# A change to a kernel

A Trainium2 kernel in raw Bass. Each change is traced through the code before it is run; then its result is given, and at the end why.

## The inputs

From the reference program:

~~~python
D_MODEL = 1024
BATCH = 1
SEQ = 256
DEPTH = 1
D_MIX = 512
N_BRANCH = 3
GLA_HEADS = 4
GLA_DK = 64
GLA_DV = 128
GLA_RANK = 16
GLA_TAU = 16.0
GLA_CHUNK = 64
POOL_WINDOWS = (2, 4, 8, 16)
POOL_GROUPS = 4
POOL_GC = D_MIX // POOL_GROUPS
MOBA_HEADS = 8
MOBA_DH = D_MIX // MOBA_HEADS
MOBA_BLOCK = 256
MOBA_TOPK = 3
MOBA_QBLOCK = 128
D_FF = -(-8 * D_MODEL // (3 * 256)) * 256
EPS = 1e-6
NEG = -1e30
IN_SIZES = (GLA_HEADS * GLA_DK, GLA_HEADS * GLA_DK, GLA_HEADS * GLA_DV, GLA_RANK,
            GLA_HEADS * GLA_DV, D_MIX, D_MIX, D_MIX, D_MIX, N_BRANCH * D_MODEL)
D_IN = sum(IN_SIZES)
D_FF_2 = 2816
HEAD_DIM = 64
NSA_HEADS = 8
NSA_KV_GROUPS = 2
NSA_HPG = NSA_HEADS // NSA_KV_GROUPS
CMP_BLOCK = 32
CMP_STRIDE = 16
CMP_HIDDEN = 256
SEL_BLOCK = 64
SEL_TOP_N = 16
SEL_Q_BLOCK = 64
WINDOW = 512
WIN_Q_BLOCK = 128
FOX_HEADS = 8
FOX_Q_BLOCK = 128
MEM_LEN = 256
MEM_HEADS = 4
MEM_HEAD_DIM = D_MODEL // MEM_HEADS
NUM_BUCKETS = 32
MAX_DISTANCE = 128
RMS_EPS = 1e-6
def setup_inputs(seed=0):
    out = dict(first_inputs(seed))
    for name, value in second_inputs(seed + 1).items():
        if name != "x":
            out[name + "_2"] = value
    return out
def setup_inputs(seed=0):
    import zlib
    import numpy as np
    out = dict(_drawn_inputs(seed))
    spreads = {}
    factors = {'gla_b_g': 2.933,
     'ffn1_norm_2': 8.0,
     'mix_norm_2': 8.0,
     'cmp_pos_k_2': 8.0,
     'cmp_pos_v_2': 3.42,
     'mem_q_norm_2': 8.0,
     'mem_kv_norm_2': 8.0,
     'ffn2_norm_2': 23.991,
     'final_norm_2': 8.378}
    for name, (base, spread) in spreads.items():
        noise = np.random.default_rng([zlib.crc32(name.encode()), seed]).standard_normal(out[name].shape)
        drawn = base * np.exp(spread * noise) if base else spread * noise
        out[name] = __import__('jax').numpy.asarray(drawn.astype(out[name].dtype))
    for name, factor in factors.items():
        out[name] = (out[name] * factor).astype(out[name].dtype)
    return out
~~~

## The kernel

This version passes the check below. Parts that the changes do not touch are left out, as marked.

~~~python
import itertools
from contextlib import ExitStack
import numpy as np
import concourse.bass as bass
from concourse import mybir
F32 = mybir.dt.float32
F32R = mybir.dt.float32r
U8 = mybir.dt.uint8
ALU = mybir.AluOpType
ACT = mybir.ActivationFunctionType
AX = mybir.AxisListType.X
NEG = -1e30
EPS = 1e-6
T = 256
D = 1024
FF = 2816
UNIT = 1024
# ... lines 18 to 72 left out
    units, chunks, at, held = [], {}, 0, []
    for name, weight, cols, rows in weight_chunks():
        n = len(cols) * (2 if isinstance(weight, tuple) else 1)
        kt = min(rows // 128, max(1, UNIT // n))
# ... lines 77 to 82 left out
        for name, k0, k, n in itertools.chain(*held):
# ... lines 84 to 89 left out
C_ID, C_CM, C_INV, C_ROW, C_RST = 0, 128, 512, 576, 577
# ... lines 91 to 130 left out
    def did(self, *key):
        self.n += 1
        if Signal.counting:
            self.value[key] = self.n
        assert self.value[key] == self.n, (self.sem.name, key)
        return self.sem, 1
    def at(self, *key):
        return self.sem, self.value.get(key, 0) if Signal.counting else self.value[key]
# ... lines 139 to 141 left out
    def at(self):
        return self.sem, 16 * self.times
# ... lines 144 to 146 left out
    def wait_ge(self, sem, value):
        if self.seen.get(sem.name, 0) < value:
            self.seen[sem.name] = value
            self.e.wait_ge(sem, value)
# ... lines 151 to 158 left out
        self.tiles, self.sem_full, self.sem_out, self.where = tiles, full, out, {}
# ... lines 160 to 162 left out
    def take(self, ring, *key):
        first, n = (0, 4) if ring == "big" else (4, 4)
        b = first + self.turn[ring] % n
        self.turn[ring] += 1
        self.uses[b] += 1
        self.where[key] = (b, self.uses[b])
        return self.tiles[b]
    def tile(self, *key):
        return self.tiles[self.where.get(key, (4, 1))[0]]
    def empty(self, *key):
        b, n = self.where[key]
        return self.sem_out[b], n - 1
# ... lines 175 to 177 left out
    def filled(self, *key):
        return self.sem_full[self.where[key][0]], 1
    def out(self, *key):
        b, n = self.where.get(key, (4, 0))
        return self.sem_out[b], n
    def emptied(self, *key):
        return self.sem_out[self.where.get(key, (4, 0))[0]], 1
class Split:
    def __init__(self, hi, lo, first, ready, second=None):
        self.hi, self.lo, self.first, self.ready, self.second = hi, lo, first, ready, second
    def of(self, f, n):
        hi, lo, first = self.second if self.second and f >= 4 else (self.hi, self.lo, self.first)
        return hi[:, first + f:first + f + n, :], lo[:, first + f:first + f + n, :]
# ... lines 191 to 194 left out
PRODUCTS = {"qk": ("b", "n0"), "g1": ("s", "n0"), "gv": ("a", "n0"), "gr": ("a", "n0"), "pu": ("b", "n0"),
# ... lines 196 to 221 left out
def order(chunks, n_units):
    left, split = {}, [0]
# ... lines 224 to 241 left out
        left[name] = STEPS[name]
# ... lines 243 to 371 left out
def build(nc, io):
    with ExitStack() as ctx:
        def sem(name):
            return ctx.enter_context(nc.semaphore(name))
        ctx.enter_context(nc.sbuf_tensor("slab", [128, ROOM // 4], F32))
# ... lines 377 to 400 left out
        row = fix.new("row", [128, D])
        sm = fix.new("sm", [128, 392])
        stat = fix.new("stat", [128, 64])
        junk = fix.new("junk", [128, 512])
        expo = fix.new("expo", [128, 8])
# ... lines 406 to 410 left out
        ident = cst[:, C_ID:C_ID + 128]
# ... lines 412 to 460 left out
        xe = ff.new("xe", [128, 2, D], off=arena)
        xrow = ff.new("xrow", [128, 2, 512], off=late)
        assert ff.off <= late
        m2 = Region("m2_", arena)
# ... lines 465 to 474 left out
        y2 = m2.new("y", [128, 2, D])
# ... lines 476 to 508 left out
        wide = nc.dram_tensor("wide", [128, 4096], F32).ap()
# ... lines 510 to 518 left out
        def small(stage, n, *key):
            if key not in small_at:
                small_at[key] = small_top[stage]
                small_top[stage] += n
                assert small_top[stage] <= (64 if stage == "all" else 392)
            return sm[:, small_at[key]:small_at[key] + n]
# ... lines 525 to 531 left out
        ps = Banks(banks, [sem(f"bank{i}_full") for i in range(8)], [sem(f"bank{i}_out") for i in range(8)])
# ... lines 533 to 538 left out
        w_hi, w_lo, used = signal("weights_upper"), signal("weights_lower"), signal("unit_multiplied")
        x_hi, x_lo, x_new = signal("features_upper"), signal("features_lower"), signal("x_updated")
        squared, sums, root_v, root = signal("squares"), signal("sums_of_squares"), signal("root_var"), signal("root")
        polish, diag_v, wide_r = signal("root_polish"), signal("root_diagonal"), signal("root_across")
        ones_set, expo_set, warm = signal("ones_set"), signal("exponent_set"), signal("first_table")
        gated = signal("gates_mixed")
# ... lines 545 to 554 left out
        end_v, end_a = signal("end_products"), signal("end_scaled")
        half_done = signal("last_product_first_tokens")
        land = {n: Landing(sem("l_" + n)) for n in (
            "raw0", "xT0", "xT1", "xT2", "xT3", "memT", "x0", "x1", "ident", "cst", "cols", "msk", "wg2", "wpl", "gnw", "row", "alibi", "row2", "pos0", "pos1", "hot",
            "tbl", "w2k0", "w2k1", "w2v", "mem", "decays", "dec", "scr", "wide", "rel0", "rel1", "row3", "ck_out",
            "cv_out", "ck", "cv")}
        land["kvx"] = Landing(sem("l_kvx"), 2)
        land.update({f"w1{i}": Landing(sem(f"l_w1{i}"), 4) for i in range(2)})
        units, chunks, _ = unit_plan()
        plan = list(order(chunks, len(units)))
        ends = {name: chunks[name][-1] for name in chunks}
# ... lines 566 to 593 left out
        norms = [Norm(i, f"n{i}", memx if i == 4 else x) for i in range(7)]
# ... lines 595 to 597 left out
        def x_at(i, n, t):
            return ps.out(f"{SUMMED[i]}{n}", t) if i in SUMMED else x_new.at(i, n, t)
# ... lines 600 to 630 left out
        FEATURES = {"moba": "yc", "fox": "ofox", "win": "onsa"}
# ... lines 632 to 659 left out
        def tensor(q):
            e = q.e
            ps.restart()
            def unit(name, j, u):
                kind, of = PRODUCTS[name]
                xs, ids = parts[of], chunks[name]
                _, kt, n, k0 = units[u]
                hi = slot(whi, u)[:, 0:kt * n].rearrange("p (k n) -> p k n", n=n)
                lo = slot(wlo, u)[:, 0:kt * n].rearrange("p (k n) -> p k n", n=n)
                n_out = {"a": 2, "b": n // 256, "s": 1}[kind]
                if j == 0:
                    for i in range(n_out):
                        ps.take("big", name, i)
                        q.wait_ge(*ps.empty(name, i))
                out = [ps.tile(name, i) for i in range(n_out)]
                first, last = j == 0, j == len(ids) - 1
                if u < NFIRST:
                    for k in range(kt):
                        q.wait_ge(*xs.ready(k0 + k))
                        q.wait_ge(*w_lo.at(u, k))
                        for f in range(n // 128):
                            o = out[f // 2][:, 256 * (f % 2):256 * (f % 2) + 256]
                            c = slice(128 * f, 128 * f + 128)
                            e.matmul(o, hi[:, k, c], xs.h(k0 + k), start=first and k == 0 and f % 2 == 0, stop=False,
                                     skip_group_check=True)
                            e.matmul(o, lo[:, k, c], xs.h(k0 + k), start=False, stop=False, skip_group_check=True)
                            r = e.matmul(o, hi[:, k, c], xs.l(k0 + k), start=False, stop=last and k == kt - 1,
                                         skip_group_check=True)
                    r.then_inc(*used.did(u))
                    return
                for k in range(kt):
                    q.wait_ge(*xs.ready(k0 + k))
                q.wait_ge(*w_lo.at(u, 0))
                if name == "f2dn1" and j >= len(ids) - 2:
                    last_units(j, len(ids) - 1, u, kt, n, k0, out, xs)
                elif kind == "a":
                    for k in range(kt):
                        for t in range(2):
                            o = out[t][:, 0:n]
                            xh = xs.h(k0 + k)[:, t * 128:t * 128 + 128]
                            xl = xs.l(k0 + k)[:, t * 128:t * 128 + 128]
                            e.matmul(o, xh, hi[:, k, :], start=first and k == 0, stop=False)
                            e.matmul(o, xh, lo[:, k, :], start=False, stop=False)
                            r = e.matmul(o, xl, hi[:, k, :], start=False, stop=last and k == kt - 1)
                elif kind == "b":
                    for f in range(n // 128):
                        o = out[f // 2][:, 256 * (f % 2):256 * (f % 2) + 256]
                        c = slice(128 * f, 128 * f + 128)
                        for k in range(kt):
                            e.matmul(o, hi[:, k, c], xs.h(k0 + k), start=first and k == 0 and f % 2 == 0, stop=False,
                                     skip_group_check=True)
                            e.matmul(o, lo[:, k, c], xs.h(k0 + k), start=False, stop=False, skip_group_check=True)
                            r = e.matmul(o, hi[:, k, c], xs.l(k0 + k), start=False, stop=last and k == kt - 1,
                                         skip_group_check=True)
                else:
                    o = out[0][0:n, 0:T]
                    for k in range(kt):
                        e.matmul(o, hi[:, k, :], xs.h(k), start=k == 0, stop=False)
                        e.matmul(o, lo[:, k, :], xs.h(k), start=False, stop=False)
                        r = e.matmul(o, hi[:, k, :], xs.l(k), start=False, stop=k == kt - 1)
# ... lines 720 to 741 stand in the diff
                    s = ps.take("small", "x", tag, (f0 + f) // 2)
                    q.wait_ge(*ps.empty("x", tag, (f0 + f) // 2))
                    for i in range(2):
                        for t in range(2):
# ... lines 746 to 751 stand in the diff
            def across(i):
                q.wait_ge(*ones_set.at())
                q.wait_ge(*diag_v.at(i))
                s = ps.take("small", "across", i)
                q.wait_ge(*ps.empty("across", i))
                for t in range(2):
                    r = e.matmul(s[:, 128 * t:128 * t + 128], ones[:, :], diag[:, t, :], start=True, stop=True)
                r.then_inc(*ps.filled("across", i))
# ... lines 760 to 763 left out
            def gla():
                s = ps.take("small", "gla_logits")
                q.wait_ge(*ps.empty("gla_logits"))
# ... lines 767 to 771 left out
                r.then_inc(*ps.filled("gla_logits"))
                for _ in range(6):
                    yield
                for pr in range(2):
                    for _ in range(4):
                        yield
                    for pair in range(4):
                        ss = [ps.take("small", "gla_level", 2 * pr + par, pair) for par in range(2)]
                        for par in range(2):
                            q.wait_ge(*ps.empty("gla_level", 2 * pr + par, pair))
                        q.wait_ge(*gla_v.at("scaled", pr, pair // 2))
                        for i in range(4):
                            lv, w = 2 * pair + i // 2, slice(128 * (i % 2), 128 * (i % 2) + 128)
                            for par in range(2):
                                pa = slice(64 * par, 64 * par + 64)
                                kk, qq = ((lKQ[pa, lv, w], lKQ[pa, lv, w]) if lv < 7
                                          else (gqk[pa, pr, w], gqk[pa, 2 + pr, w]))
                                r = e.matmul(ss[par][:, 128 * i:128 * i + 128], kk, qq, start=True, stop=True)
                                if i == 3:
                                    r.then_inc(*ps.filled("gla_level", 2 * pr + par, pair))
                        if pair < 3:
                            yield
                    for par in range(2):
                        pa, h = slice(64 * par, 64 * par + 64), 2 * pr + par
                        s = ps.take("small", "gla_cross", h)
                        q.wait_ge(*ps.empty("gla_cross", h))
                        e.matmul(s[:, 0:128], lKQ[pa, 7, 0:128], lKQ[pa, 7, 128:256], start=True,
                                 stop=True).then_inc(*ps.filled("gla_cross", h))
                yield
                yield
                for j in range(2):
                    s = ps.take("small", "gla_values", j)
                    q.wait_ge(*ps.empty("gla_values", j))
# ... lines 805 to 831 left out
            def scores_of(name, pair, qb, score, ready):
                L = 128 * (qb + 1)
                ss = [ps.take("small", name, "scores", qb, g) for g, _ in pair]
# ... lines 835 to 844 left out
            def together(name, score, value, ready, values_ready):
# ... lines 846 to 854 left out
                def values(qb):
# ... lines 856 to 860 left out
                    for f in range(4):
                        for k in range(qb + 1):
                            for half_ in range(2):
                                h = 2 * f + half_
                                r = e.matmul(s[64 * half_:64 * half_ + 64, 128 * f:128 * f + 128], value(h, k),
                                             PTs[qb][:, h * (qb + 1) + k, :], start=f == 0 and k == 0, stop=k == qb,
                                             skip_group_check=True, tile_position=(0, 64 * half_))
# ... lines 868 to 907 left out
            def cmp():
# ... lines 909 to 950 left out
                ss = [ps.take("small", "cmp", "scores", i) for i in range(2)]
# ... lines 952 to 1020 left out
            def gf_tokens():
                yield
                s = ps.take("small", "gf_tokens")
                q.wait_ge(*ps.empty("gf_tokens"))
# ... lines 1025 to 1027 left out
                r.then_inc(*ps.filled("gf_tokens"))
            def mem_head(h):
                s = ps.take("small", "mem", "scores", h)
                q.wait_ge(*ps.empty("mem", "scores", h))
# ... lines 1032 to 1037 left out
                r.then_inc(*ps.filled("mem", "scores", h))
                yield
                yield
                s = ps.take("small", "mem", "turned", h)
                q.wait_ge(*ps.empty("mem", "turned", h))
                q.wait_ge(*normed.at("mem", h))
                for i in range(4):
                    r = e.transpose(s[:, 128 * i:128 * i + 128], cP[:, i // 2, h, 128 * (i % 2):128 * (i % 2) + 128], ident)
                r.then_inc(*ps.filled("mem", "turned", h))
                yield
                s = ps.take("small", "x", "co", h)
                q.wait_ge(*ps.empty("x", "co", h))
                q.wait_ge(*ps.out("mem", "turned", h))
                q.wait_ge(*land["cv"].at())
                for f in range(2):
                    c = slice(256 * h + 128 * f, 256 * h + 128 * f + 128)
# ... lines 1054 to 1056 left out
                r.then_inc(*ps.filled("x", "co", h))
            def first(i):
                for t in range(2):
                    q.wait_ge(*x_at(i, 0, t))
                half(i, 0)
            def second(i):
                for t in range(2):
                    q.wait_ge(*x_at(i, 1, t))
                half(i, 1)
                yield from rest(i)
            def begin():
                q.wait_ge(*ones_set.at())
                for _ in range(20):
                    e.matmul(banks[7][:, 0:128], ones[:, :], ones[:, :], start=True, stop=True)
            def mixed_half(n):
                for t in range(2):
# ... lines 1073 to 1085 stand in the diff
                tasks={"gla": gla, "pool": pool, "moba": moba, "fox": fox, "cmp": cmp, "sel": lambda: selected(0, "sel"),
                       "win": lambda: selected(1, "win"), "rel": rel_bias,
                       "memory": memory, "gf_tokens": gf_tokens, **{f"mem{h}": lambda h=h: mem_head(h) for h in range(4)},
                       "mixed_first": later(lambda: mixed_half(0), 2),
                       "mixed_second": later(lambda: mixed_half(1)),
                       "y_first": once(lambda: y_half(0)), "y_second": once(lambda: y_half(1)),
                       "rest0": lambda: rest(0), "rest1": lambda: rest(1), "rest2": lambda: rest(2),
                       "first3": once(lambda: first(3)), "first5": once(lambda: first(5)), "first6": once(lambda: first(6)),
                       "second3": lambda: second(3), "second5": lambda: second(5), "second6": lambda: second(6)})
        def scalar(q):
            e = q.e
            def split(u):
                if u >= NSPL:
                    q.wait_ge(*used.at(u - NSPL))
# ... lines 1100 to 1105 left out
            def upper(tag, f0, n, scale=None):
                for f in range(f0, f0 + n, 2):
                    hi, _ = parts[tag].of(f, 2)
# ... lines 1109 to 1114 left out
                    if scale is None:
                        e.activation(hi, p2, ACT.Copy).then_inc(*x_hi.did(tag, f // 2))
                    else:
                        q.wait_ge(*land["cols"].at())
                        e.activation(hi[:, 0, :], p2[:, 0, :], ACT.Identity, scale=col(scale, f))
                        e.activation(hi[:, 1, :], p2[:, 1, :], ACT.Identity,
                                     scale=col(scale, f + 1)).then_inc(*x_hi.did(tag, f // 2))
            def half(i, n):
                upper(norms[i].dst, 4 * n, 4, norms[i].name)
            def square(out, in_, accum, *key):
                if squared.n:
                    q.wait_ge(squared.sem, squared.n)
                e.activation(out, in_, ACT.Square, accum_out=accum).then_inc(*squared.did(*key))
# ... lines 1128 to 1131 left out
            def rows_out(name, out):
                m = norm_of(name)
                for t in range(2):
                    o = out[:, t, :]
                    q.wait_ge(*used.at(ends[name]))
                    q.wait_ge(*root.at(m.i))
                    e.activation(o, ps.tile(name, t)[:, 0:o.shape[-1]], ACT.Identity,
                                 scale=m.r[:, t:t + 1]).then_inc(*ps.emptied(name, t))
            def sigmoids(name, out):
                m = norm_of(name)
                for t in range(2):
                    q.wait_ge(*used.at(ends[name]))
# ... lines 1144 to 1155 left out
            def out_rms(i, name, n):
                ss = small("all", 4, "rms", i, "ss")
                for t in range(2):
                    q.wait_ge(*used.at(ends[name]))
                    square(junk[:, :], ps.tile(name, t)[:, :], ss[:, 2 * n + t:2 * n + t + 1], "rms", i, n, t)
# ... lines 1161 to 1169 left out
            def gla():
# ... lines 1171 to 1199 left out
                for j in range(2):
                    s, ss = ps.tile("gla_values", j), small("m1", 4, "gla_ss", j)
# ... lines 1202 to 1229 left out
            def together(name):
                Ps, PTs = PB2[name]
                def softmax_of(qb, heads, *key):
                    nm, total = stat_of(name, "minus", qb), stat_of(name, "sums", qb)
# ... lines 1234 to 1240 left out
                    e.activation(PTs[qb][:, b:b + 4, :], ps.tile(name, "turned", qb, b)[:, :].rearrange("p (i t) -> p i t", i=4),
                                 ACT.Copy).then_inc(*ps.emptied(name, "turned", qb, b))
                def upper_of(qb):
                    if name in FEATURES:
                        w = slice(128 * qb, 128 * qb + 128)
                        if name == "win":
                            src = onsa[:, :, w]
                            q.wait_ge(*ps.out("win", "values", qb))
                        else:
                            src = ps.tile(name, "values", qb)[:, :].rearrange("p (f t) -> p f t", f=4)
                            q.wait_ge(*ps.full(name, "values", qb))
                        hi, _ = parts[FEATURES[name]].of(0, 4)
# ... lines 1253 to 1305 left out
            def gf_tokens():
                yield
                q.wait_ge(*ps.full("gf_tokens"))
                e.activation(gf[:, :, :], ps.tile("gf_tokens")[:, 0:64].rearrange("p (t c) -> p t c", t=2),
                             ACT.Sigmoid).then_inc(*ps.emptied("gf_tokens"))
            def mem_head(h):
                s, mx, total = ps.tile("mem", "scores", h), small("m2", 2, "mem", "peak", h), small("m2", 2, "mem", "sums", h)
                q.wait_ge(*mem_v.at("peak", h))
                for qb in range(2):
                    r = e.activation(cP[:, qb, h, :], s[:, 256 * qb:256 * qb + 256], ACT.Exp, bias=mx[:, qb:qb + 1],
                                     accum_out=total[:, qb:qb + 1])
# ... lines 1317 to 1319 left out
                q.wait_ge(*ps.full("mem", "turned", h))
                e.activation(cPT[:, h, :, :], ps.tile("mem", "turned", h)[:, :].rearrange("p (i t) -> p i t", i=4),
                             ACT.Copy).then_inc(*ps.emptied("mem", "turned", h))
                yield
                upper("co", 2 * h, 2)
            def first(i):
                half(i, 0)
                yield
                for t in range(2):
                    q.wait_ge(*x_at(i, 0, t))
                squares(i, 0)
            def second(i):
                half(i, 1)
                for t in range(2):
                    q.wait_ge(*x_at(i, 1, t))
# ... lines 1335 to 1337 left out
            def new(i, n):
                half(i, n)
                if n:
                    for n in range(2):
                        for t in range(2):
                            q.wait_ge(*x_at(i, n, t))
                        squares(i, n)
            def begin():
                q.wait_ge(*ones_set.at())
                e.activation(junk[:, 0:1], ones[:, 0:1], ACT.Copy).then_inc(*warm.did())
            def squares0(n):
                q.wait_ge(*warm.at())
# ... lines 1350 to 1356 stand in the diff
            def end_first():
                yield
# ... lines 1359 to 1366 stand in the diff
                    q.wait_ge(*used.at(chunks["f2dn1"][-3]))
                    e.activation(xe[:, t, 0:512], xrow[:, t, :], ACT.Identity,
                                 scale=small("all", 1, "end", "r", t)).then_inc(*end_a.did(t))
                q.wait_ge(*end_a.at(1))
                e.dma_start(io["out"].rearrange("a (k p) d -> p (a k) d", p=128)[:, 1, 0:512], xe[:, 1, 0:512]).then_inc(s_out, 16)
            e.dma_start(cols[:, :], io["cols"]).then_inc(land["cols"].sem, 16)
            ended = {"gv": lambda: rows_out("gv", gv), "gr": out_gr, "mv": lambda: rows_out("mv", mv),
# ... lines 1374 to 1386 left out
            run(q, split=split, end=ended,
                do={"begin": begin, **{f"quarter0_{n}": lambda n=n: upper("n0", 2 * n, 2, norms[0].name) for n in range(4)},
                    **{f"squares0_{n}": lambda n=n: squares0(n) for n in range(2)},
                    **{f"new{i}_{n}": lambda i=i, n=n: new(i, n) for i in (1, 2) for n in range(2)},
                    "end": end},
# ... lines 1392 to 1397 left out
        def vector(q):
# ... lines 1399 to 1404 left out
            def lower(tag, f0, n, scale=None):
                for f in range(f0, f0 + n, 2):
                    p2 = (given[tag][0][:, f:f + 2, :] if tag in given
                          else ps.tile("x", tag, f // 2)[:, :].rearrange("p (i t) -> p i t", i=2))
                    hi, lo = parts[tag].of(f, 2)
# ... lines 1410 to 1417 left out
                    r.then_inc(*(x_lo.did(tag, f // 2) if tag in given else ps.emptied("x", tag, f // 2)))
            def half(i, n):
                lower(norms[i].dst, 4 * n, 4, norms[i].name)
            def rstd(y, n, stage, *key):
                v, w = small(stage, n, "rstd", "v", *key), small(stage, n, "rstd", "w", *key)
                q.wait_ge(*root_v.at("power", *key))
                e.tensor_tensor(w, v, y, ALU.mult).then_inc(*polish.did(1, *key))
# ... lines 1425 to 1504 left out
            def sum_of(i):
                ss, s2, r = (small("all", n, "rms", i, w) for n, w in ((4, "ss"), (2, "s2"), (2, "r")))
                e.tensor_tensor(s2, ss[:, 0:2], ss[:, 2:4], ALU.add).then_inc(*sums.did("rms", i))
                rstd(r, 2, "all", "rms", i)
                for n in range(2):
                    for t in range(2):
                        xx, ff_ = x[:, t, 512 * n:512 * n + 512], fb[i][:, t, 512 * n:512 * n + 512]
# ... lines 1512 to 1515 left out
            def out_sum(i, name, n, factor):
                for t in range(2):
                    xx = x[:, t, 512 * n:512 * n + 512]
# ... lines 1519 to 1627 left out
                    e.tensor_tensor(g4, tmp, g4, ALU.mult).then_inc(*gla_v.did("gated", j))
# ... lines 1629 to 1660 left out
            def together(name, ready):
                Ps, PTs = PB2[name]
                def peaks(qb, n, part, *key):
                    L = 128 * (qb + 1)
# ... lines 1665 to 1702 left out
                    e.tensor_copy(PTs[qb][:, b:b + 4, :], ps.tile(name, "turned", qb, b)[:, :].rearrange("p (i t) -> p i t", i=4)
                                  ).then_inc(*ps.emptied(name, "turned", qb, b))
# ... lines 1705 to 1713 left out
                def lower_of(qb, src, signal_, first_):
                    w, tag = slice(128 * qb, 128 * qb + 128), FEATURES[name]
                    hi, lo = parts[tag].of(0, 4)
# ... lines 1717 to 1753 left out
            def cmp():
# ... lines 1755 to 1789 left out
                for qb, n in enumerate((7, 15)):
                    total, rec, cc = (small("m2", 8, "cmp", w, qb) for w in ("sums", "inverse", "gate"))
# ... lines 1792 to 1844 left out
            def out_kv():
                e.tensor_reduce(folding[:, :], ident.rearrange("p (g c) -> p c g", g=4), AX, ALU.add).then_inc(*nsa_v.did("folding"))
                for i in range(2):
                    e.memset(R[i][:, :, 30:32], 0.0)
                q.wait_ge(*used.at(ends["kv"]))
                q.wait_ge(*ps.out("across", 3))
                e.tensor_tensor(kvs[:, :, :], ps.tile("kv", 0)[:, :].rearrange("p (i t) -> p i t", i=2), norms[3].wide(),
                                ALU.mult).then_inc(*ps.emptied("kv", 0))
            def rows_of(i, swapped):
                if swapped:
                    q.wait_ge(*land["kvx"].at())
                else:
                    q.wait_ge(*ps.out("kv", 0))
                    q.wait_ge(*ps.out("pos"))
                for g in range(2):
                    half_ = 1 - g if swapped else g
                    pa = slice(64 * half_, 64 * half_ + 64)
                    src = (kvx if swapped else kvs)[pa, i, half_:half_ + 1]
                    windows = bass.AP(tensor=src.tensor, offset=src.offset, ap=[list(src.ap[0]), [2, 16], [16, 15]])
# ... lines 1864 to 1866 left out
            def out_ksw():
                p2 = ps.tile("ksw", 0)[:, :].rearrange("p (i t) -> p i t", i=2)
                q.wait_ge(*used.at(ends["ksw"]))
                q.wait_ge(*ps.out("across", 3))
                e.tensor_tensor(ksw[:, :, :], p2, norms[3].wide(), ALU.mult).then_inc(*ps.emptied("ksw", 0))
            def mem_head(h):
                mx, total, rec = (small("m2", 2, "mem", w, h) for w in ("peak", "sums", "inverse"))
# ... lines 1874 to 1877 left out
                e.tensor_scalar(mx, mx, -1.0, None, ALU.mult).then_inc(*mem_v.did("peak", h))
                yield
                q.wait_ge(*mem_a.at("exp", h))
                e.reciprocal(rec, total).then_inc(*ps.emptied("mem", "scores", h))
                q.wait_ge(*ps.out("mem", "scores", h))
                e.tensor_tensor(cP[:, :, h, :], cP[:, :, h, :], spread(rec, 256), ALU.mult).then_inc(*normed.did("mem", h))
# ... lines 1884 to 1886 left out
            def first(i):
                half(i, 0)
            def second(i):
                half(i, 1)
                yield from rest(i)
            def begin():
                e.memset(ones[:, :], 1.0).then_inc(*ones_set.did())
            def end_first():
                yield
                for t in range(2):
                    q.wait_ge(*x_at(7, 0, t))
# ... lines 1898 to 1933 stand in the diff
                     "qn": lambda: kept("qn", qn, 0.125), "ksw": out_ksw}
            for n in range(2):
                for i in range(3):
                    ended[f"br{i}{n}"] = lambda i=i, n=n: out_mixed(
                        f"br{i}{n}", i, n, "m", gates, mixed, mtmp, i - 1 if i else None)
                for i in (1, 0):
                    ended[f"up{i}{n}"] = lambda i=i, n=n: out_mixed(f"up{i}{n}", i, n, "y", gg, y2, ytmp, None if i else 1)
# ... lines 1941 to 1953 left out
            run(q, split=split, end=ended,
                do={"begin": begin, **{f"quarter0_{n}": lambda n=n: lower("n0", 2 * n, 2, norms[0].name) for n in range(4)},
                    "sum0": lambda: sum_of(0), "sum1": lambda: sum_of(1),
                    **{f"new{i}_{n}": lambda i=i, n=n: half(i, n) for i in (1, 2) for n in range(2)},
                    "end": end},
# ... lines 1959 to 1964 left out
        def gpsimd(q):
            e = q.e
            def power(y, total, n, mean, stage, *key):
                v = small(stage, n, "rstd", "v", *key)
                e.tensor_scalar(v, total, mean, EPS, ALU.mult, ALU.add).then_inc(*root_v.did("var", *key))
                q.wait_ge(*root_v.at("var", *key))
                q.wait_ge(*expo_set.at())
                e.tensor_tensor(y, v, expo[:, 0:n], ALU.pow).then_inc(*root_v.did("power", *key))
            def rest(i):
                q.wait_ge(*sums.at(i))
# ... lines 1975 to 1977 left out
            def rms(i):
                q.wait_ge(*sums.at("rms", i))
# ... lines 1980 to 1993 left out
            def pool():
                for i in range(2):
                    q.wait_ge(*ps.out("pu", i))
                q.wait_ge(*gla_v.at("gated", 1))
# ... lines 1998 to 2012 left out
                for g in range(4):
                    r = e.tensor_tensor(inv[:, 16 * g:16 * g + 16], (t1, t2)[g % 2][:, g, 16:32],
                                        cst[:, C_INV + 16 * g:C_INV + 16 * g + 16], ALU.mult)
# ... lines 2016 to 2024 left out
            def decay():
                for _ in range(2):
                    yield
                q.wait_ge(*land["dec"].at())
                mask = cst[:, C_CM:C_CM + 128].unsqueeze(1).to_broadcast([128, 8, 128])
                e.tensor_tensor(dec0[:, :, :], dec[:, :, 0:128], mask, ALU.add)
# ... lines 2031 to 2039 stand in the diff
                       "rest2": lambda: rest(2), "second3": lambda: second(3), "second5": lambda: second(5),
                       "second6": lambda: second(6)})
        def sync(q):
            e = q.e
            def load(name, out, in_):
                e.dma_start(out, in_).then_inc(land[name].sem, 16)
            def fetch(u):
                if u < len(units):
                    off, k, n, _ = units[u]
                    src = bass.AP(tensor=io["wflat"].tensor, offset=off, ap=[[k * n, 128], [1, k * n]])
                    e.dma_start(raw[u % NRAW][:, 0:k * n], src).then_inc(s_raw[u % NRAW], 16)
# ... lines 2051 to 2059 left out
            def x_is_new(i):
                for n in range(2):
                    for t in range(2):
                        q.wait_ge(*x_at(i, n, t))
            def row2():
                x_is_new(1)
                load("row2", row[:, :], bcast(io["norm_ffn_post"], D))
            def mixer2():
                q.wait_ge(*land["ck_out"].at())
                q.wait_ge(*land["cv_out"].at())
                for i, n in enumerate(("cmp_pos_k_2", "cmp_pos_v_2")):
# ... lines 2071 to 2076 left out
            def decay():
# ... lines 2078 to 2081 left out
                q.wait_ge(*used.at(ends["f1dn1"]))
# ... lines 2083 to 2085 left out
            def rel_bias():
# ... lines 2087 to 2096 left out
                for qb in range(2):
                    L = 128 * (qb + 1)
                    src = bass.AP(tensor=wide.tensor, offset=255 - 128 * qb, ap=[[4095, 128], [512, 8], [1, L]])
# ... lines 2100 to 2106 left out
            def load_w1():
                yield
                for i, n in enumerate(("cmp_k_w1_2", "cmp_v_w1_2")):
                    src = io[n].rearrange("a (i p) h -> p (a i) h", p=128)
# ... lines 2111 to 2144 left out
            def end():
# ... lines 2146 to 2153 left out
            for i in range(4):
# ... lines 2155 to 2159 left out
                for c, sem in enumerate((land["raw0"].sem, s_raw[0])):
                    src = bass.AP(tensor=io["wflat"].tensor, offset=off + n * c, ap=[[2 * n, 128], [1, n]])
# ... lines 2162 to 2175 left out
        block = ctx.enter_context(nc.Block())
# ... lines 2177 to 2193 left out
def lay_out(inputs):
    arrays = {n: np.ascontiguousarray(inputs[n]) for n in _RAW}
    units, chunks, total = unit_plan()
    flat = np.empty(total, np.float32)
    for name, weight, cols, rows in weight_chunks():
        ws = weight if isinstance(weight, tuple) else (weight,)
        w = np.concatenate([np.asarray(inputs[n])[0][:, cols] for n in ws], 1)
        for u in chunks[name]:
            off, k, n, k0 = units[u]
# ... lines 2203 to 2217 left out
def kernel(**inputs):
# ... lines 2219 to 2222 left out
    io = {n[3:]: nc.dram_tensor(n, a.shape, mybir.dt.from_np(a.dtype), kind="ExternalInput").ap()
          for n, a in arrays.items()}
    io["out"] = nc.dram_tensor("out", (1, T, D), F32, kind="ExternalOutput").ap()
# ... lines 2226 to 2228 left out
~~~

## The check

Each version is built for the chip and then run in the instruction-level simulator with its race detector on. The run must end, and the outputs must be finite and agree with the reference within bounds. A version can fail by a data race, a semaphore race, a deadlock, NaN or inf, wrong values, a read of memory that it has not written, or a refusal by the build. The simulator fills memory that was never written with NaN and refuses most reads of bytes that still belong to an earlier tile. The race detector takes semaphore waits and drains, with what follows from them, as order. Queue order serves between TensorE's matmuls and transposes, except in the row-tile case below; on another engine it does not order a compute instruction's write after an earlier compute instruction's read, whatever the distance. It also counts as data races, when nothing orders them, two engines on one PSUM bank and 32-partition quadrant, reads included; two matmuls from different row tiles of one tiling mode into one bank and quadrant; and two Pool instructions in which different Q7 cores both read or both write the same 16 partitions, the cores being counted from each operand's start partition. A wait on an engine's compute instruction covers its earlier compute instructions. Most reads of SBUF or PSUM bytes last written under another tensor's name are refused, padding included.

## Change 1, to the kernel above

~~~diff
--- before.py
+++ after.py
@@ -720,22 +720,25 @@
                 if name != "f2dn1" or j < len(ids) - 2:
                     r.then_inc(*used.did(u))
             def last_units(j, last, u, kt, n, k0, out, xs):
-                def of(v, kv, t):
+                def of(v, kv, t, c):
                     h = slot(whi, v)[:, 0:kt * n].rearrange("p (k n) -> p k n", n=n)
                     l = slot(wlo, v)[:, 0:kt * n].rearrange("p (k n) -> p k n", n=n)
                     for k in range(kt):
-                        o = out[t][:, 0:n]
+                        o = out[t][:, c]
                         xh = xs.h(kv + k)[:, t * 128:t * 128 + 128]
                         xl = xs.l(kv + k)[:, t * 128:t * 128 + 128]
-                        e.matmul(o, xh, h[:, k, :], start=False, stop=False)
-                        e.matmul(o, xh, l[:, k, :], start=False, stop=False)
-                        r = e.matmul(o, xl, h[:, k, :], start=False, stop=v == u and j == last and k == kt - 1)
+                        e.matmul(o, xh, h[:, k, c], start=False, stop=False, skip_group_check=c.start > 0)
+                        e.matmul(o, xh, l[:, k, c], start=False, stop=False, skip_group_check=c.start > 0)
+                        r = e.matmul(o, xl, h[:, k, c], start=False, stop=v == u and j == last and k == kt - 1,
+                                     skip_group_check=c.start > 0)
                     return r
-                r = of(u, k0, 0)
+                r = of(u, k0, 0, slice(0, n))
                 if j == last:
-                    r.then_inc(*half_done.did())
-                    of(u - 1, k0 - kt, 1).then_inc(*used.did(u - 1))
-                    of(u, k0, 1).then_inc(*used.did(u))
+                    r.then_inc(*half_done.did("block"))
+                    of(u - 1, k0 - kt, 1, slice(0, n // 2))
+                    of(u, k0, 1, slice(0, n // 2)).then_inc(*half_done.did("columns"))
+                    of(u - 1, k0 - kt, 1, slice(n // 2, n)).then_inc(*used.did(u - 1))
+                    of(u, k0, 1, slice(n // 2, n)).then_inc(*used.did(u))
             def turned(tag, f0, n, src):
                 q.wait_ge(*land["ident"].at())
                 for f in range(0, n, 2):
@@ -746,6 +749,20 @@
                             r = e.transpose(s[:, 256 * i + 128 * t:256 * i + 128 * t + 128],
                                             src(t)[:, 128 * (f + i):128 * (f + i) + 128], ident)
                     r.then_inc(*ps.filled("x", tag, (f0 + f) // 2))
+            def turned_blocks(tag, f0, src, stands):
+                q.wait_ge(*land["ident"].at())
+                tiles = [ps.take("small", "x", tag, f0 // 2 + b) for b in range(2)]
+                for b in range(2):
+                    q.wait_ge(*ps.empty("x", tag, f0 // 2 + b))
+                for t in range(2):
+                    q.wait_ge(*stands(t))
+                    for b in range(2):
+                        for i in range(2):
+                            f = 2 * b + i
+                            r = e.transpose(tiles[b][:, 256 * i + 128 * t:256 * i + 128 * t + 128],
+                                            src(t)[:, 128 * f:128 * f + 128], ident)
+                        if t:
+                            r.then_inc(*ps.filled("x", tag, f0 // 2 + b))
             def half(i, n):
                 m = norms[i]
                 turned(m.dst, 4 * n, 4, lambda t: m.src[:, t, 512 * n:512 * n + 512])
@@ -1073,13 +1090,10 @@
                     q.wait_ge(*gated.at("m", 2, n, t))
                 turned("mixed", 4 * n, 4, lambda t: mixed[:, t, 512 * n:512 * n + 512])
             def y_half(n):
-                for t in range(2):
-                    q.wait_ge(*gated.at("y", 0, n, t))
-                turned("y", 4 * n, 4, lambda t: y2[:, t, 512 * n:512 * n + 512])
+                turned_blocks("y", 4 * n, lambda t: y2[:, t, 512 * n:512 * n + 512], lambda t: gated.at("y", 0, n, t))
             def new(i, n):
-                for t in range(2):
-                    q.wait_ge(*x_at(i, n, t))
-                half(i, n)
+                turned_blocks(norms[i].dst, 4 * n, lambda t: norms[i].src[:, t, 512 * n:512 * n + 512],
+                              lambda t: x_at(i, n, t))
             run(q, unit=unit,
                 do={"begin": begin,
                     **{f"new{i}_{n}": lambda i=i, n=n: new(i, n) for i in (1, 2) for n in range(2)}},
@@ -1350,7 +1364,7 @@
                 for t in range(2):
                     q.wait_ge(*land[f"x{t}"].at())
                 squares(0, n)
-            es = small("all", 4, "end", "ss")
+            es = small("m2", 5, "end", "ss")
             def last_square(n, t):
                 q.wait_ge(*x_at(7, n, t))
                 square(junk[:, :], x[:, t, 512 * n:512 * n + 512], es[:, 2 * n + t:2 * n + t + 1], "end", n, t)
@@ -1359,8 +1373,11 @@
                 for t in range(2):
                     last_square(0, t)
             def end():
-                for t in range(2):
-                    last_square(1, t)
+                last_square(1, 0)
+                q.wait_ge(*end_v.at("added"))
+                square(junk[:, 0:256], x[:, 1, 512:768], es[:, 3:4], "end", 1, 1)
+                q.wait_ge(*x_at(7, 1, 1))
+                square(junk[:, 0:256], x[:, 1, 768:1024], es[:, 4:5], "end", 1, 2)
                 for t in range(2):
                     q.wait_ge(*root.at("end", t))
                     q.wait_ge(*end_v.at("first", t))
@@ -1898,36 +1915,36 @@
                     q.wait_ge(*land["row3"].at())
                     e.tensor_tensor(xrow[:, t, :], x[:, t, 0:512], row[:, 0:512], ALU.mult).then_inc(*end_v.did("first", t))
             def end():
-                es = small("all", 4, "end", "ss")
-                def added(t):
-                    xx = x[:, t, 512:1024]
-                    q.wait_ge(*(used.at(ends["f2dn1"]) if t else half_done.at()))
-                    e.scalar_tensor_tensor(out=xx, in0=ps.tile("f2dn1", t)[:, :], scalar=0.5, in1=xx, op0=ALU.mult,
-                                           op1=ALU.add).then_inc(*ps.emptied("f2dn1", t))
-                def weighed(t):
-                    q.wait_ge(*ps.out("f2dn1", t))
+                es, total = small("m2", 5, "end", "ss"), small("m2", 1, "end", "total")
+                left, right = slice(512, 768), slice(768, 1024)
+                def added(t, c, ready, done):
+                    q.wait_ge(*ready)
+                    e.scalar_tensor_tensor(out=x[:, t, c], in0=ps.tile("f2dn1", t)[:, c.start - 512:c.stop - 512], scalar=0.5,
+                                           in1=x[:, t, c], op0=ALU.mult, op1=ALU.add).then_inc(*done)
+                def weighed(t, c, stands, *key):
+                    q.wait_ge(*stands)
                     q.wait_ge(*used.at(chunks["f2dn1"][-3]))
-                    e.tensor_tensor(xe[:, t, 512:1024], x[:, t, 512:1024], row[:, 512:1024],
-                                    ALU.mult).then_inc(*end_v.did("weighed", t))
-                def sum_of_squares(t):
-                    q.wait_ge(*squared.at("end", 1, t))
-                    e.tensor_tensor(small("all", 1, "end", "s2", t), es[:, t:t + 1], es[:, 2 + t:3 + t],
-                                    ALU.add).then_inc(*sums.did("end", t))
-                def scaled(t):
+                    e.tensor_tensor(xe[:, t, c], x[:, t, c], row[:, c], ALU.mult).then_inc(*end_v.did("weighed", *key))
+                def scaled(t, *key):
                     q.wait_ge(*root.at("end", t))
-                    q.wait_ge(*end_v.at("weighed", t))
+                    q.wait_ge(*end_v.at("weighed", *key))
                     e.tensor_scalar(xe[:, t, 512:1024], xe[:, t, 512:1024], small("all", 1, "end", "r", t), None,
                                     ALU.mult).then_inc(*end_v.did("second", t))
-                added(0)
-                weighed(0)
-                sum_of_squares(0)
-                added(1)
+                added(0, slice(512, 1024), half_done.at("block"), ps.emptied("f2dn1", 0))
+                weighed(0, slice(512, 1024), ps.out("f2dn1", 0), 0)
+                q.wait_ge(*squared.at("end", 1, 0))
+                e.tensor_tensor(small("all", 1, "end", "s2", 0), es[:, 0:1], es[:, 2:3], ALU.add).then_inc(*sums.did("end", 0))
+                added(1, left, half_done.at("columns"), end_v.did("added"))
+                weighed(1, left, end_v.at("added"), 1)
+                q.wait_ge(*squared.at("end", 1, 1))
+                e.scalar_tensor_tensor(out=total, in0=es[:, 1:2], scalar=EPS * D, in1=es[:, 3:4], op0=ALU.add,
+                                       op1=ALU.add).then_inc(*sums.did("end", 1))
+                added(1, right, used.at(ends["f2dn1"]), ps.emptied("f2dn1", 1))
+                weighed(1, right, ps.out("f2dn1", 1), 2)
                 rstd(small("all", 1, "end", "r", 0), 1, "all", "end", 0)
-                sum_of_squares(1)
-                weighed(1)
-                scaled(0)
+                scaled(0, 0)
                 rstd(small("all", 1, "end", "r", 1), 1, "all", "end", 1)
-                scaled(1)
+                scaled(1, 2)
             ended = {"qk": lambda: kept("qk", gqk, 0.125), "g1": lambda: few("g1", 16, g1T), "gr": out_gr, "pu": out_pu,
                      "mq": lambda: kept("mq", mq, 0.125), "mk": lambda: kept("mk", mk), "qf": lambda: kept("qf", qf, 0.125),
                      "kf": lambda: kept("kf", kf), "gf": lambda: few("gf", 32, gfT), "kv": out_kv,
@@ -2031,9 +2048,15 @@
                 e.tensor_tensor(dec[:, :, 128:256], dec[:, :, 128:256], mask, ALU.add).then_inc(*fox_g.did("biases"))
                 yield
             def end():
-                for t in range(2):
-                    q.wait_ge(*sums.at("end", t))
-                    power(small("all", 1, "end", "r", t), small("all", 1, "end", "s2", t), 1, 1.0 / D, "all", "end", t)
+                q.wait_ge(*sums.at("end", 0))
+                power(small("all", 1, "end", "r", 0), small("all", 1, "end", "s2", 0), 1, 1.0 / D, "all", "end", 0)
+                q.wait_ge(*sums.at("end", 1))
+                q.wait_ge(*squared.at("end", 1, 2))
+                v, r = small("m2", 1, "end", "total"), small("all", 1, "end", "r", 1)
+                w = small("all", 1, "rstd", "v", "end", 1)
+                e.tensor_scalar(w, small("m2", 5, "end", "ss")[:, 4:5], v, 1.0 / D, ALU.add, ALU.mult).then_inc(*root_v.did("var", "end", 1))
+                q.wait_ge(*root_v.at("var", "end", 1))
+                e.tensor_tensor(r, w, expo[:, 0:1], ALU.pow).then_inc(*root_v.did("power", "end", 1))
             e.memset(expo[:, :], -0.5).then_inc(*expo_set.did())
             run(q, do={"sum0": lambda: rms(0), "sum1": lambda: rms(1), "end": end},
                 tasks={"gla": gla, "pool": pool, "decay": decay, "memory": memory, "rest0": lambda: rest(0), "rest1": lambda: rest(1),
~~~

### Trace

1. The diff, hunk by hunk.
- Tensor, `last_units`: `of` gains a column slice `c`. Block 1's last two units are split into left and right halves of the tile. `half_done` gains keys "block" and "columns".
- Tensor, `turned_blocks`: new. Two small-ring tiles are taken together, and the transposes run t-outer.
- Tensor, `y_half` and `new`: both now call `turned_blocks`.
- Scalar, `es`: moves from stage "all" (4) to "m2" (5).
- Scalar, `end`: block 1's square is split into columns 512:768 and 768:1024, into `es` 3 and 4.
- Vector, `end`: block 1's add and weighting are split. A new `total` is added, and the sums are rearranged.
- GpSimd, `end`: block 1's variance is formed from `es[:, 4:5]` and `total`.

2. Shape of the last product. `f2dn1` is added into `x[:, t, 512:1024]`, and the vector read of `ps.tile("f2dn1", 0)[:, c.start - 512:c.stop - 512]` covers 0:512, so n = 512. `unit` takes the tiles with `ps.take("big", name, i)`. `take` returns `self.tiles[b]` with b in 0..3. There are eight full/out semaphores, `bank0` to `bank7`, and `banks[7]` is one tile, so a tile is one bank. A tile of 512 fp32 is 2 KiB, which the Trainium skill's PSUM page gives as exactly one bank. Block 1's left half (columns 0:256) and right half (256:512) therefore lie in the same bank and on the same 128 partitions.

3. Arithmetic of `last_units`. At j = len-2, only `of(u, k0, 0, 0:512)` runs. At j = last, block 0 runs for u, then block 1 left for u-1 and u, then block 1 right for u-1 and u. Each of the four (unit, block) pairs covers all 512 columns once, with `start=False` onto partials of earlier units. No `first_mm` is issued midway, so no bits are cleared. `kt` and `n` are reused for u-1 as before. Values are right here. The right half's matmuls pass `skip_group_check`, since the left half's last one already has stop=True. How a stop on part of a group is treated is not printed.

4. Who touches block 1's bank after "columns"? Tensor order:
- `of(u, k0, 1, slice(0, n // 2)).then_inc(*half_done.did("columns"))`
- `of(u - 1, k0 - kt, 1, slice(n // 2, n)).then_inc(*used.did(u - 1))`
- `of(u, k0, 1, slice(n // 2, n)).then_inc(*used.did(u))`

There is no wait between these lines. `of` contains only matmuls, so TensorE goes straight on to write columns 256:512 of that bank.

Vector: `added(1, left, half_done.at("columns"), end_v.did("added"))` waits for half_done = 2, then reads `ps.tile("f2dn1", 1)[:, 0:256]`.

Does anything order this read against the right-half matmuls? The read's only new wait is "columns", which is met before those matmuls. Earlier vector waits do not help: "block" is half_done = 1, `used.at(chunks["f2dn1"][-3])` is an earlier unit, and `squared.at("end", 1, 0)` and its sources concern block 0. In the other direction, TensorE waits on nothing from `end_v`. The two accesses are unordered.

Disjoint columns do not save it. The PSUM page states that TensorE writes and VectorE reads in one bank × quadrant collide even at disjoint columns, and the check counts that as a data race. All four quadrants are shared. The race follows on every schedule, since no chain of waits links the two.

5. Was it safe before? The old `added(1)` waited for `used.at(ends["f2dn1"])`, the last matmul of block 1. The old early read was of block 0's tile, whose matmuls all precede `half_done`; block 1's matmuls go to another bank. The new `added(0, ...)` keeps that property: `half_done.at("block")` comes after block 0's last matmul. Only the left-column add breaks it. `added(1, right, used.at(ends["f2dn1"]), ...)` is also safe.

6. `turned_blocks`. With f0 = 4, tiles 2 and 3 of the tag are taken, then both are awaited empty. Two of four small banks are held, and their emptying depends on earlier tenants whose fills were issued earlier on TensorE, so no cycle is visible. Order: t=0 writes columns 0:128 and 256:384 of both tiles; t=1 writes 128:256 and 384:512. `if t: r.then_inc(*ps.filled(...))` fires once per tile, after that tile's fourth transpose, so tile 0's readers start while TensorE works in tile 1, another bank. Counts per tile stay at one. `stands(t)` replaces the same waits, now per block. Closed by `if t:`.

7. `es` and `total`. The scalar writes es 0..2 and then `es[:, 3:4]` and `es[:, 4:5]`; each `square` first waits for the previous one. Vector reads es 1 and 3 after `squared.at("end", 1, 1)`, which covers the earlier squares. GpSimd reads es 4 after `squared.at("end", 1, 2)`, and `total` after `sums.at("end", 1)`. The variance is (es4 + es1 + es3 + EPS·D)/D, which equals mean square + EPS. `w` uses key `"rstd", "v", "end", 1`, the one `rstd` reads. GpSimd operands are all SBUF. "m2" grows by 6 columns against an assert of 392 whose total lies in lines left out, and "all" shrinks.

8. Split columns of `x` and `xe`. The scalar squares x 512:768 after `end_v.at("added")`, while vector's right add writes 768:1024, which is disjoint. `weighed(1, left, ...)` waits for "added", and the right one waits for `ps.out("f2dn1", 1)`. `scaled(1, 2)` waits for the later "weighed" key, which covers key 1. `junk[:, 0:256]` is rewritten only after `square` waits for the previous square. No second fault shows.

9. Forecast. The certain fault is step 4: VectorE reads columns 0:256 of block 1's bank on "columns" while TensorE writes 256:512 of the same bank with nothing between. The only doubts ahead of it are the unprinted "m2" total and the group check, and neither shows a refusal. A PSUM bank conflict should be reported first.

Verdict before the run: it fails with a data race (chance of passing: 4 in 100).

### Result

The version failed with a data race.

~~~text
PsumBankConflict: PSUM bank conflict (core 0): DVE READ(ps1) and the earlier PE WRITE(ps1) both use PSUM bank 1, partitions 0-31, and nothing orders them: the earlier instruction is PE instruction #7155 and engine DVE is only synchronized with PE instructions through #7143.
Prior Instruction I-12570 :  PE Matmult out=[dt.float32@ps1_set+256:[[512, 128], [1, 256]]] in=[dt.float32r@whi1_58_set+768:[[1024, 128], [1, 256]], dt.float32r@f_hid_lo_125_set+5504:[[5632, 128], [1, 128]]] start_tensor_calc=False stop_tensor_calc=True tile_size=(128, 128) tile_position=(0, 0)  update:S[unit_multiplied]++1
Current Instruction I-4602 : DVE TensorScalarPtr wait:S[last_product_first_tokens]>=2 out=[dt.float32@x_49_set+1536:[[2048, 128], [1, 256]]] in=[dt.float32@ps1_set:[[512, 128], [1, 256]], 0.5, dt.float32@x_49_set+1536:[[2048, 128], [1, 256]]] op0=AluOpType.mult reverse0=False op1=AluOpType.add reverse1=False apply_transpose=False is_tensor_scalar_addr=False is_scalar_tensor_tensor=True is_tensor_tensor_scan=False negate_second_output=False  update:S[end_products]++1
~~~

## Trying a fix

Step 4 found this: DVE waits last_product_first_tokens >= 2 and reads ps1 columns 0:256, synchronized only through PE #7143, while PE #7155 writes columns 256:512. The remaining PE work needs another bank; delaying the read would discard the overlap.

~~~diff
--- before.py
+++ after.py
@@ -721,23 +721,22 @@
                     r.then_inc(*used.did(u))
             def last_units(j, last, u, kt, n, k0, out, xs):
-                def of(v, kv, t, c):
+                def of(v, kv, o, t, c, start=False, stop=False):
                     h = slot(whi, v)[:, 0:kt * n].rearrange("p (k n) -> p k n", n=n)
                     l = slot(wlo, v)[:, 0:kt * n].rearrange("p (k n) -> p k n", n=n)
                     for k in range(kt):
-                        o = out[t][:, c]
                         xh = xs.h(kv + k)[:, t * 128:t * 128 + 128]
                         xl = xs.l(kv + k)[:, t * 128:t * 128 + 128]
-                        e.matmul(o, xh, h[:, k, c], start=False, stop=False, skip_group_check=c.start > 0)
-                        e.matmul(o, xh, l[:, k, c], start=False, stop=False, skip_group_check=c.start > 0)
-                        r = e.matmul(o, xl, h[:, k, c], start=False, stop=v == u and j == last and k == kt - 1,
-                                     skip_group_check=c.start > 0)
+                        e.matmul(o, xh, h[:, k, c], start=start and k == 0, stop=False)
+                        e.matmul(o, xh, l[:, k, c], start=False, stop=False)
+                        r = e.matmul(o, xl, h[:, k, c], start=False, stop=stop and k == kt - 1)
                     return r
-                r = of(u, k0, 0, slice(0, n))
+                r = of(u, k0, out[0][:, 0:n], 0, slice(0, n), stop=j == last)
                 if j == last:
                     r.then_inc(*half_done.did("block"))
-                    of(u - 1, k0 - kt, 1, slice(0, n // 2))
-                    of(u, k0, 1, slice(0, n // 2)).then_inc(*half_done.did("columns"))
-                    of(u - 1, k0 - kt, 1, slice(n // 2, n)).then_inc(*used.did(u - 1))
-                    of(u, k0, 1, slice(n // 2, n)).then_inc(*used.did(u))
+                    of(u, k0, out[1][:, 0:n // 2], 1, slice(0, n // 2))
+                    of(u - 1, k0 - kt, out[1][:, 0:n], 1, slice(0, n), stop=True).then_inc(*used.did(u - 1))
+                    s = ps.take("big", "f2dn1", 2)
+                    q.wait_ge(*ps.empty("f2dn1", 2))
+                    of(u, k0, s[:, 0:n // 2], 1, slice(n // 2, n), start=True, stop=True).then_inc(*used.did(u))
             def turned(tag, f0, n, src):
                 q.wait_ge(*land["ident"].at())
@@ -1918,7 +1917,7 @@
                 es, total = small("m2", 5, "end", "ss"), small("m2", 1, "end", "total")
                 left, right = slice(512, 768), slice(768, 1024)
-                def added(t, c, ready, done):
+                def added(t, c, src, ready, done):
                     q.wait_ge(*ready)
-                    e.scalar_tensor_tensor(out=x[:, t, c], in0=ps.tile("f2dn1", t)[:, c.start - 512:c.stop - 512], scalar=0.5,
+                    e.scalar_tensor_tensor(out=x[:, t, c], in0=src, scalar=0.5,
                                            in1=x[:, t, c], op0=ALU.mult, op1=ALU.add).then_inc(*done)
                 def weighed(t, c, stands, *key):
@@ -1931,14 +1930,14 @@
                     e.tensor_scalar(xe[:, t, 512:1024], xe[:, t, 512:1024], small("all", 1, "end", "r", t), None,
                                     ALU.mult).then_inc(*end_v.did("second", t))
-                added(0, slice(512, 1024), half_done.at("block"), ps.emptied("f2dn1", 0))
+                added(0, slice(512, 1024), ps.tile("f2dn1", 0)[:, :], half_done.at("block"), ps.emptied("f2dn1", 0))
                 weighed(0, slice(512, 1024), ps.out("f2dn1", 0), 0)
                 q.wait_ge(*squared.at("end", 1, 0))
                 e.tensor_tensor(small("all", 1, "end", "s2", 0), es[:, 0:1], es[:, 2:3], ALU.add).then_inc(*sums.did("end", 0))
-                added(1, left, half_done.at("columns"), end_v.did("added"))
+                added(1, slice(512, 1024), ps.tile("f2dn1", 1)[:, :], used.at(chunks["f2dn1"][-2]), end_v.did("added"))
                 weighed(1, left, end_v.at("added"), 1)
                 q.wait_ge(*squared.at("end", 1, 1))
                 e.scalar_tensor_tensor(out=total, in0=es[:, 1:2], scalar=EPS * D, in1=es[:, 3:4], op0=ALU.add,
                                        op1=ALU.add).then_inc(*sums.did("end", 1))
-                added(1, right, used.at(ends["f2dn1"]), ps.emptied("f2dn1", 1))
+                added(1, right, ps.tile("f2dn1", 2)[:, 0:256], used.at(ends["f2dn1"]), ps.emptied("f2dn1", 1))
                 weighed(1, right, ps.out("f2dn1", 1), 2)
                 rstd(small("all", 1, "end", "r", 0), 1, "all", "end", 0)
~~~

All writes to block 1's bank now precede used(u - 1), which the early add awaits. The last unit's right columns start a separate group in the next big bank, after its former tenant is emptied, and a second add takes them in. Bank 1 keeps one emptied count. Risks are the left-out ring bookkeeping, the m2 space total and a conflict elsewhere hidden by the first message; none appears in the printed code. Chance of passing: 83 in 100.

The patched version passed the check.

The run confirms that the patch cures the fault: TensorE's last writes now go to a new tile in another bank, and VectorE does not read that tile until `used.at(ends["f2dn1"])`. It does not test the bank choice alone, and the patched version was not run on a chip. Given up is half of the intended overlap: unit u - 1's right half now precedes the early read, and only unit u's remains beside it.

## Why change 1 failed

The rule is that two engines may not be in one bank and quadrant unordered, disjoint columns included; the check's statement and the Trainium skill's PSUM page both give it. Before the change, `used.at(ends["f2dn1"])` put the whole read after block 1's last matmul. On a chip the harm comes when the accesses overlap: that page measures wrong reads and status 1004 for a TensorE write against a VectorE read.

The trace in hindsight. The forecast was right, and step 4 decided it. Step 5 rightly cleared the block 0 read and the right-half read. The result answers the doubts of step 9: neither the "m2" total nor the group check stopped this version before the bank conflict was reported, and the patched version passes with the same "m2" columns. It no longer stops a group on part of its columns, so it says nothing more on step 3's remark. Step 6's absence of a cycle over the small ring rested partly on left-out lines; the patched version passes with `turned_blocks` untouched.

To carry over. When a product's columns are split so that a reader can start early, check whether any columns still to be written share a PSUM bank and a quadrant with a read by another engine; if so, a semaphore on the first half alone does not make the read safe: the later writes must be ordered before or after the read, or go to another bank or quadrant.
